# A change to a kernel

A Trainium2 kernel in Tile. Each change is traced through the code before it is run; then its result is given, and at the end why.

## The inputs

From the reference program:

~~~python
D_MODEL = 1024
BATCH = 1
SEQ = 1024
DEPTH = 1
DEC_BATCH = 8
DEC_SEQ = 1
PAST_LEN = 8192
PAGE_SIZE = 128
N_HEADS = 8
HEAD_DIM_K = 128
HEAD_DIM_V = 128
QK_DIM = N_HEADS * HEAD_DIM_K
V_DIM = N_HEADS * HEAD_DIM_V
QKV_DIM = 2 * QK_DIM + V_DIM
SHORT_CONV = 4
CHUNK = 64
CONF_DIM = D_MODEL // 2
CONF_CONV = 31
D_FF = 2816
FFN_CONV = 3
IN_COLS = QKV_DIM + V_DIM + 2 * N_HEADS + 2 * CONF_DIM + 2 * D_MODEL
NORM_EPS = 1e-6
kernel_name = "hybrid_gated_deltanet_conformer_convffn_step"
_first_inputs = setup_inputs
_narrow_inputs = setup_inputs
~~~

The reference program's inputs, by name, type and shape:

~~~text
x_prompt: float32 [1, 1024, 1024]
x_sample: float32 [8, 1, 1024]
state_delta: float32 [1, 8, 8, 128, 128]
state_qkv_conv: float32 [1, 8, 3, 3072]
state_conf_conv: float32 [1, 8, 30, 512]
state_ffn_conv: float32 [1, 8, 2, 5632]
norm_mix_w: float32 [1, 1024]
w_in: float32 [1, 1024, 7184]
conv_qkv_w: float32 [1, 4, 3072]
a_log: float32 [1, 8]
dt_bias: float32 [1, 8]
delta_norm_w: float32 [1, 128]
w_o_delta: float32 [1, 1024, 1024]
conf_conv_w: float32 [1, 31, 512]
conf_conv_b: float32 [1, 512]
conf_ln_w: float32 [1, 512]
conf_ln_b: float32 [1, 512]
w_o_conf: float32 [1, 512, 1024]
w_out: float32 [1, 1024, 1024]
norm_ffn_w: float32 [1, 1024]
w_up: float32 [1, 1024, 5632]
ffn_conv_w: float32 [1, 3, 5632]
ffn_conv_b: float32 [1, 5632]
w_down: float32 [1, 2816, 1024]
norm_final_w: float32 [1024]
~~~

## The kernel

This version passes the check below. Parts that the changes do not touch are left out, as marked.

~~~python
from contextlib import ExitStack
import numpy as np
import concourse.bass as bass
import concourse.tile as tile
from concourse import mybir
F32 = mybir.dt.float32
F32R = mybir.dt.float32r
I32 = mybir.dt.int32
AF = mybir.ActivationFunctionType
ALU = mybir.AluOpType
PSUM = bass.MemoryType.PSUM
DRAM = bass.MemoryType.DRAM
P = 128
D = 1024
KT = D // P
T = 1024
NB = 8
NT = T + NB
TH = 344
NTH = 3
NH = 8
NC = T // P
HB = 32
CONF = 512
CI = CONF // P
CW = 31
SC = 4
FF = 2816
NF = FF // P
FW = 3
EPS = 1e-6
Q = NT // 4
HB2 = 2 * Q
KH = KT // 2
FH = NF // 2
MAGIC = 1597463007.0
ZP = 3
QS = float(P) ** -0.5
C_ID = 0
C_TRI = 128
C_X0 = 256
C_MEAN = C_X0 + 256
C_N = C_MEAN + 128
C_MID = C_N
C_SUF = C_MID + 128
C_ALL = C_SUF + 128
IN_SHAPES = dict(
# ... lines 48 to 54 left out
OUT_SHAPES = dict(
# ... lines 56 to 58 left out
def body(tc, I, O):
    nc = tc.nc
    top = ExitStack()
    R = dict(reuse_waits="tile")
    def mul(out, a, b):
        nc.vector.tensor_tensor(out=out, in0=a, in1=b, op=ALU.mult)
    def add(out, a, b):
        nc.vector.tensor_tensor(out=out, in0=a, in1=b, op=ALU.add)
    def sub(out, a, b):
        nc.vector.tensor_tensor(out=out, in0=a, in1=b, op=ALU.subtract)
    def stt(out, a, s, b, op0, op1):
        nc.vector.scalar_tensor_tensor(out=out, in0=a, scalar=s, in1=b, op0=op0, op1=op1)
    def split(hi, lo, x):
        nc.scalar.copy(hi, x)
        sub(lo, x, hi.bitcast(F32))
    with top:
        top.enter_context(tc.manual_schedule(engines={mybir.EngineType.PE}))
        dram = top.enter_context(tc.tile_pool(name="dram", bufs=1, space=DRAM))
        cp = top.enter_context(tc.tile_pool(name="const", bufs=1, side="left", **R))
        wst, ast, mst = ExitStack(), ExitStack(), ExitStack()
        wp = wst.enter_context(tc.tile_pool(name="wp", bufs=2, side="left", **R))
        ap = ast.enter_context(tc.tile_pool(name="act", bufs=1, side="left", **R))
        mmp = mst.enter_context(tc.tile_pool(name="mmp", bufs=2, space=PSUM, **R))
        const = cp.tile([P, C_N], F32, name="const")
        ident = const[:, C_ID:C_ID + P]
        ones = cp.tile([P, P], F32, name="ones")
# ... lines 85 to 88 left out
        nrm = cp.tile([P, 3, KT], F32, name="nrm")
        th = [(t * TH, TH, TH if t < 2 else T - 2 * TH) for t in range(NTH)]
        def rsqrt(out, x, pool, shape, iters=3):
            t = pool.tile(shape, F32, tag="rs_t", name="rs_t")
            nc.vector.tensor_scalar(out=out.bitcast(I32), in0=x.bitcast(I32), scalar1=-0.5, scalar2=MAGIC,
                                    op0=ALU.mult, op1=ALU.add)
            for _ in range(iters):
                mul(t, out, out)
                stt(t, t, -0.5, x, ALU.mult, ALU.mult)
                stt(out, t, 1.5, out, ALU.add, ALU.mult)
# ... lines 99 to 114 left out
        def load_w(src, pool, htag="whi", ltag="wlo", bufs=3):
            kt = src.shape[1]
            hi = pool.tile([P, kt, P], F32R, tag=htag, name="whi", bufs=bufs)
            lo = pool.tile([P, kt, P], F32R, tag=ltag, name="wlo", bufs=bufs)
            return split_w(src, hi, lo)
        def split_w(src, hi, lo):
            kt = src.shape[1]
            for k in range(0, kt, 4):
                raw = wp.tile([P, 4, P], F32, tag="wraw", name="wraw")
                nc.sync.dma_start(raw, src[:, k:k + 4, :])
                nc.scalar.copy(hi[:, k:k + 4], raw)
                weng["e"].tensor_tensor(out=lo[:, k:k + 4], in0=raw, in1=hi[:, k:k + 4].bitcast(F32), op=ALU.subtract)
            return hi, lo
        def next_w():
            while wstate["i"] < wstate["n"] and len(wstate["ready"]) < 3:
                wstate["ready"].append(load_w(wlist[wstate["i"]], wp))
                wstate["i"] += 1
            return wstate["ready"].pop(0)
        bg = []
        def tick():
            for job in list(bg):
                if job["wait"] > 1:
                    job["wait"] -= 1
                    continue
                try:
                    job["wait"] = int(2 * (next(job["gen"]) or 1))
                except StopIteration:
                    job["done"] = True
                    bg.remove(job)
        def spawn(gen, wait=1):
            job = dict(gen=gen, wait=wait, done=False)
            bg.append(job)
            return job
        def finish(job):
            while not job["done"]:
                tick()
        def gemm(ps, w, rhs, kt, sel=None):
# ... lines 152 to 164 left out
        def mmtile():
            return mmp.tile([P, TH], F32, tag="mm", name="mm")
        cst = ExitStack()
        cf = cst.enter_context(tc.tile_pool(name="conf", bufs=1, side="left", **R))
        hhi = [ap.tile([P, KT, TH], F32R, tag=f"ahi{t}", name=f"hhi{t}") for t in range(NTH)]
        hlo = [ap.tile([P, KT, TH], F32R, tag=f"alo{t}", name=f"hlo{t}") for t in range(NTH)]
        def hrhs(t):
            return (lambda k: hhi[t][:, k, :]), (lambda k: hlo[t][:, k, :])
        def col_rsqrt_g(pool, ps1, ps2, acc, w, scale, wait=4, urgent=False):
# ... lines 174 to 176 left out
            r = pool.tile([P, nj], F32, tag="nrm_r", name="nrm_r", bufs=2)
            x = pool.tile([P, nj], F32, tag="nrm_x", name="nrm_x", bufs=2)
# ... lines 179 to 195 left out
        cqw = cp.tile([P, NH, 3, SC], F32, name="cqw")
        ccw = cp.tile([P, CI, CW], F32, name="ccw")
        ccv = cp.tile([P, 3, CI], F32, name="ccv")
        dnw = cp.tile([P, 1], F32, name="dnw")
        bab = cp.tile([16, 1], F32, name="bab")
        alog = cp.tile([P, NH], F32, name="alog")
        d_gc = dram.tile([2, NH * NC, P], F32, name="d_gc")
        d_dec = dram.tile([2, NB, NH], F32, name="d_dec")
        d_og = dram.tile([NH, P, T], F32, name="d_og")
        d_c = dram.tile([CI, P, T], F32, name="d_c")
        d_ga = dram.tile([KT, P, NT], F32, name="d_ga")
        d_gb = dram.tile([KT, P, NT], F32, name="d_gb")
        d_ch = dram.tile([CI, P, NT], F32, name="d_ch")
        d_vn = dram.tile([NH, NB, P], F32, name="d_vn")
        d_x1 = dram.tile([KT, P, NT], F32, name="d_x1")
        d_y = dram.tile([NF, P, NT], F32, name="d_y")
        hs = ExitStack()
        dp = hs.enter_context(tc.tile_pool(name="dp", bufs=1, side="right", **R))
        zdec = dp.tile([P, NH, NB], F32, name="zdec")
        cdec = dp.tile([P, CI, NB], F32, name="cdec")
        bdec = dp.tile([P, NB, NH], F32, name="bdec")
        adec = dp.tile([P, NB, NH], F32, name="adec")
        od = dp.tile([P, NH, NB], F32, name="od")
        ogd = dp.tile([P, NH, NB], F32, name="ogd")
        sgp = hs.enter_context(tc.tile_pool(name="sgp", bufs=4, side="right", **R))
        hstk = ExitStack()
        flags = dict()
        Xs = []
        hp = hstk.enter_context(tc.tile_pool(name="hp", bufs=1, side="right", **R))
        pst = hs.enter_context(tc.tile_pool(name="pst", bufs=3, space=PSUM, **R))
        psc = hs.enter_context(tc.tile_pool(name="psc", bufs=1, space=PSUM, **R))
        qpo = hp.tile([P, 24, SC - 1], F32, name="qpo")
        cpo = cf.tile([P, CI, CW - 1], F32, name="cpo")
        tt = hp.tile([P, NC, P], F32, name="tt")
        nc.gpsimd.memset(tt, 0.0)
        def trp():
            return pst.tile([P, 512], F32, tag="tr", name="tr")
        def load_x(t, between={}):
            t0 = t * TH
            slots = ((hp, "vs", 1), (hp, "am", 2), (hp, "vb", 1), (hp, "oo", 1)), \
                ((hp, "vT", 1), (hp, "ab", 1), (hp, "gr", 1), (hp, "Sb", 1)), \
                ((hp, "zT", 1), (hp, "am", 2), (hp, "pt", 2), (hp, "kt", 1))
            xs_ = [p.tile([P, 2, TH], F32, tag=g, name="xt", bufs=b) for p, g, b in slots[t]]
            for k in range(0, KT, 2):
                nc.sync.dma_start(xs_[k // 2], I["xT"][k:k + 2, :, t0:t0 + TH].rearrange("k p t -> p k t"))
                if k in between:
                    between[k]()
            return [xs_[k // 2][:, k % 2, :] for k in range(KT)]
        def apply1(t, xk, rb, pk=()):
            for k in range(KT):
                stt(xk[k], xk[k], nrm[:, 0, k:k + 1], rb, ALU.mult, ALU.mult)
                nc.scalar.copy(hhi[t][:, k, :], xk[k])
            for k in range(KT):
                ins = (nc.gpsimd if k in pk else nc.vector).tensor_tensor(
                    out=hlo[t][:, k, :], in0=xk[k], in1=hhi[t][:, k, :].bitcast(F32), op=ALU.subtract)
            return ins
        last = {}
        def norm1(t, xk, acc, wait):
            if wait:
                yield wait
            rb = yield from col_rsqrt_g(hp, trp, trp, acc, TH, 1.0 / D, 4, True)
            last[t] = apply1(t, xk, rb, () if t == 1 else (2, 4, 6))
        w0, w1, w2 = [[wp.tile([P, KT, P], F32R, tag=g, name=g, bufs=3) for g in ("whi", "wlo")] for _ in range(3)]
        raw0 = [wp.tile([P, 4, P], F32, tag="wraw", name="wraw") for _ in range(2)]
        raw1 = cf.tile([P, KT, P], F32, tag="cacc", name="raw1")
        raw2 = hp.tile([P, KT, P], F32, tag="kT", name="raw2", bufs=2)
        acc1, acc2 = [hp.tile([P, 2, TH], F32, tag="kT", name="accs", bufs=2)[:, i, :] for i in range(2)]
        acc0 = hp.tile([P, TH], F32, tag="xs", name="acc0")
        sqt = [hp.tile([P, TH], F32, tag="raw", name="sq", bufs=2) for _ in range(2)]
        qs = [hp.tile([P, 2, TH], F32, tag="qT", name="sq", bufs=2) for _ in range(2)]
        sqt += [qs[0][:, 0, :], qs[0][:, 1, :], qs[1][:, 0, :]]
        acc1b = qs[1][:, 1, :]
        def raw_load(i):
            return lambda: nc.sync.dma_start(raw0[i], wlist[0][:, 4 * i:4 * i + 4, :])
        def sq_add(acc, x, first, eng=nc.gpsimd):
            if first:
                nc.scalar.activation(acc, x, AF.Square)
                return
            sq = sqt.pop(0)
            sqt.append(sq)
            nc.scalar.activation(sq, x, AF.Square)
            eng.tensor_tensor(out=acc, in0=acc, in1=sq, op=ALU.add)
        def split_h(w, raw, i):
            split(w[0][:, 4 * i:4 * i + 4], w[1][:, 4 * i:4 * i + 4], raw)
        with tc.manual_schedule(engines={mybir.EngineType.DVE, mybir.EngineType.Activation}):
            dmy = hp.tile([P, 1], F32, tag="fx", name="dmy")
# ... lines 282 to 311 left out
        NG = NH * NC
        bcol = hp.tile([P, NH, NC], F32, name="bcol")
        gcc = hp.tile([P, NH, NC], F32, name="gcc")
        gam = hp.tile([P, NH, NC], F32, name="gam")
        eg = hp.tile([P, NH, NC], F32, name="eg")
        gl = hp.tile([P, NH, NC], F32, name="gl")
        def tiles3(todo):
            for t in range(NTH):
                for w, ev in todo:
                    ps = mmtile()
                    gemm(ps, w, hrhs(t), KT)
                    ev(t, ps, *th[t])
        def first_tiles(evs):
            rb0 = hp.tile([P, TH], F32, tag="zs", name="rb0")
            ws = []
            nj = {}
            def norm0():
                rb = yield from col_rsqrt_g(hp, trp, trp, acc0, TH, 1.0 / D, 4, True)
                nc.scalar.copy(rb0, rb)
            def renorm0():
                yield 6
                with tc.issue_after(last[2].ins):
                    apply1(0, x0, rb0, (2, 4, 6))
# ... lines 335 to 374 left out
        def beta_alpha(bas):
            scr = hp.tile([P, T], F32, tag="vs", name="scr")
            used = dict(n=0)
            cum = hp.tile([P, 2, P], F32, tag="kt", name="cum")
            nc.sync.dma_start(cum.rearrange("p a b -> p (a b)"), I["const"][:, C_N:C_ALL])
            mid, suf = cum[:, 0], cum[:, 1]
            def carve(*sh):
                n = int(np.prod(sh))
                o, used["n"] = used["n"], used["n"] + n
                v = scr[:, o:o + n]
                return v.rearrange("p (c e) -> p c e", e=sh[-1]) if len(sh) > 1 else v
# ... lines 386 to 443 left out
        def qkv_tile(h, j, dst, sq):
            w = cqw[:, h, j, :]
            raws = []
            def ev(t, ps, t0, n, npr):
                raw = hp.tile([P, SC - 1 + TH], F32, tag="raw", name="raw", bufs=2)
# ... lines 449 to 463 left out
        def z_tile(h, dst):
            def ev(t, ps, t0, n, npr):
                nc.scalar.activation(dst[:, t0:t0 + npr], ps[:, 0:npr], AF.Silu)
                if t == 2:
                    nc.scalar.activation(zdec[:, h, :], ps[:, npr:n], AF.Silu)
            tiles3([(next_w(), ev)])
        def glu_tiles(i):
            u = cf.tile([P, CW - 1 + T], F32, tag="u", name="u")
            stc = cf.tile([P, NB, CW], F32, tag="stc", name="stc")
# ... lines 473 to 475 left out
            def ev_b(t, ps, t0, n, npr, rb=None):
                sbs[t] = cf.tile([P, TH], F32, tag="sb", name="sb")
                if rb is not None:
                    mul(sbs[t], ps, rb)
                    ps = sbs[t]
                nc.scalar.activation(sbs[t], ps, AF.Tanh, scale=0.5)
                if rb is None:
                    nc.gpsimd.tensor_scalar(out=sbs[t], in0=sbs[t], scalar1=0.5, scalar2=0.5, op0=ALU.mult, op1=ALU.add)
            def ev_a(t, ps, t0, n, npr, rb=None):
                if rb is not None:
                    stt(sbs[t], sbs[t], 1.0, rb, ALU.add, ALU.mult)
                    stt(u[:, CW - 1 + t0:CW - 1 + t0 + npr], ps[:, 0:npr], 0.5, sbs[t][:, 0:npr], ALU.mult, ALU.mult)
                    return
                mul(u[:, CW - 1 + t0:CW - 1 + t0 + npr], ps[:, 0:npr], sbs[t][:, 0:npr])
                if t == 2:
                    mul(stc[:, :, CW - 1], ps[:, npr:n], sbs[t][:, npr:n])
# ... lines 492 to 497 left out
        def conf_conv(i, u, stc):
            nc.sync.dma_start(O["cs"][i], stc)
            acc = cf.tile([P, T], F32, tag="cacc", name="cacc")
# ... lines 501 to 511 left out
        CP = NT // 4
        def conf_norm():
            for q in range(4):
                t0 = q * CP
                c = cf.tile([P, CI, CP], F32, tag="u", name="c")
                scr = cf.tile([P, 3, CP], F32, tag="cacc", name="cscr")
# ... lines 518 to 540 left out
        def gate_ev(dst):
            def ev(t, ps, t0, n, npr):
                sg = sgp.tile([P, TH], F32, tag="sg", name="sg")
                nc.scalar.activation(sg, ps, AF.Tanh, scale=0.5)
                nc.scalar.dma_start(dst[:, t0:t0 + n], sg)
            return ev
        def gate(dst):
            tiles3([(next_w(), gate_ev(dst))])
        cs = [slice(c * P, (c + 1) * P) for c in range(NC)]
        def flip(src):
            ty = hp.tile([P, T], F32, tag="ty", name="ty")
            d_t = dram.tile([P, T], F32, tag="d_t", name="d_t", bufs=2)
            nc.vector.transpose(out=ty, in_=src.rearrange("p (c b r) -> p b c r", b=4, r=HB))
            nc.gpsimd.dma_start(d_t, ty)
            tv = hp.tile([P, T], F32, tag="ty", name="tv")
            dv = d_t.rearrange("(a r) (b x) -> b r a x", r=HB, b=4)
            for b in range(4):
                nc.gpsimd.dma_start(tv[HB * b:HB * (b + 1)].rearrange("p (a x) -> p a x", a=4), dv[b])
            return tv.rearrange("p (a c s) -> p c a s", a=4, c=NC)
        def turn(src):
            for half in range(2):
                g = trp()
                gv = g.rearrange("p (c i) -> p c i", i=P)
                for i in range(4):
                    nc.tensor.transpose(gv[:, i, :], src[:, cs[half * 4 + i]], ident)
                yield half, gv
        def sumsq(src, ss, h):
            if h in (0, NH - 1):
                for half, gv in turn(src):
                    for i in range(4):
                        c = half * 4 + i
                        jk = hp.tile([P, P], F32, tag="jk", name="jk")
# ... lines 573 to 577 left out
            for c in range(NC):
                jk = hp.tile([P, P], F32, tag="jk", name="jk")
                nc.scalar.activation(jk.rearrange("p (a s) -> p a s", a=4), tv[:, c], AF.Square,
                                     accum_out=ss[:, c:c + 1])
        def delta_a(X):
# ... lines 583 to 587 left out
            d_a = dram.tile([4, NC, HB, HB], F32, tag="d_a", name="d_a", bufs=2)
            d_x = dram.tile([HB, 4, NC, HB], F32, tag="d_x", name="d_x", bufs=2)
            gr = hp.tile([P, NC, P], F32, tag="gr", name="gr")
# ... lines 591 to 593 left out
            am = hp.tile([P, NC, P], F32, tag="am", name="am", bufs=2)
# ... lines 595 to 598 left out
            pt = hp.tile([P, NC, P], F32, tag="pt", name="pt", bufs=2)
# ... lines 600 to 603 left out
            ss = hp.tile([P, NC], F32, tag="ss", name="ss")
            for half in range(2):
# ... lines 606 to 610 left out
                for i in range(4):
                    c = half * 4 + i
                    jk = hp.tile([P, P], F32, tag="jk", name="jk")
# ... lines 614 to 617 left out
            rk = hp.tile([P, NC], F32, tag="rk", name="rk")
            sc = hp.tile([P, 4, NC], F32, tag="sc", name="sc", bufs=2)
# ... lines 620 to 633 left out
            ab = hp.tile([P, HB, HB], F32, tag="ab", name="ab")
# ... lines 635 to 637 left out
            xx = hp.tile([P, HB, 8], F32, tag="xx", name="xx")
            nc.gpsimd.tensor_copy(xx.rearrange("p i s -> p (i s)"), X0c)
            yield 4
            tmp = hp.tile([P, HB, 8], F32, tag="xt", name="xt")
# ... lines 642 to 648 left out
            xr = hp.tile([P, 8, HB], F32, tag="xt", name="xr")
# ... lines 650 to 652 left out
            dt = hp.tile([P, NC, HB], F32, tag="dt", name="dt")
# ... lines 654 to 658 left out
        def delta_q(X):
# ... lines 660 to 664 left out
            gr2 = hp.tile([P, NC, P], F32, tag="gr", name="gr2")
# ... lines 666 to 676 left out
            ss = hp.tile([P, NC], F32, tag="ss", name="ss")
# ... lines 678 to 681 left out
        def delta_b(X):
# ... lines 683 to 687 left out
            kt = hp.tile([P, NC, P], F32, tag="kt", name="kt")
            vs = hp.tile([P, NC, P], F32, tag="vs", name="vs")
# ... lines 690 to 712 left out
            zs = hp.tile([P, NC, HB], F32, tag="zs", name="zs")
            xs = hp.tile([P, NC, HB], F32, tag="xs", name="xs")
# ... lines 715 to 722 left out
            yield 2
            tp_ = trp()
            tv = tp_[:, 0:256].rearrange("p (c i) -> p c i", i=HB)
            for c in range(NC):
                for e in ev:
                    nc.tensor.matmul(tv[e, c, :], xs[e, c, :], zs[e, c, :], start=True, stop=True)
            with tc.high_priority():
                for e, o in zip(ev, odd):
                    nc.scalar.copy(tt[e, :, o], tv[e])
            yield 2
            t1p = trp()
            t1v = t1p.rearrange("p (c i) -> p c i", i=64)
            z2p = trp()
            z2v = z2p.rearrange("p (c i) -> p c i", i=64)
            for c in range(NC):
                nc.tensor.transpose(t1v[0:64, c, :], tt[0:64, c, 0:64], ident[0:64, 0:64])
            for c in range(NC):
                nc.tensor.matmul(z2v[0:64, c, :], am[64:128, c, 0:64], tt[64:128, c, 64:128], start=True, stop=True)
            t1 = hp.tile([64, NC, 64], F32, tag="zs", name="t1")
            z2 = hp.tile([64, NC, 64], F32, tag="xs", name="z2")
            with tc.high_priority():
                nc.scalar.copy(t1, t1v[0:64])
                nc.scalar.activation(z2, z2v[0:64], AF.Copy, scale=-1.0)
            yield 2
            t2p = trp()
            t2v = t2p.rearrange("p (c i) -> p c i", i=64)
            for c in range(NC):
                nc.tensor.matmul(t2v[0:64, c, :], t1[:, c, :], z2[:, c, :], start=True, stop=True)
            with tc.high_priority():
                nc.scalar.copy(tt[0:64, :, 64:128], t2v[0:64])
            X["merged"] = True
            yield 2
            while h > 0 and not Xs[h - 1].get("free"):
                yield
            S = None
            oo = hp.tile([P, NC, P], F32, tag="oo", name="oo")
            ms = hp.tile([P, NC], F32, tag="ms", name="ms", bufs=2)
            for c in range(NC):
                if c > 0:
                    pk = psc.tile([P, P], F32, tag="ch", name="pk")
                    nc.tensor.matmul(pk, kT[:, cs[c]], S, start=True, stop=True)
                    with tc.high_priority():
                        stt(vs[:, c, :], pk, nc1g[:, c:c + 1], vs[:, c, :], ALU.mult, ALU.add)
                    yield 1.5
                pv = psc.tile([P, P], F32, tag="ch", name="pv")
                nc.tensor.matmul(pv, tt[:, c, :], vs[:, c, :], start=True, stop=True)
                vn = hp.tile([P, P], F32, tag="vn", name="vn", bufs=2)
                with tc.high_priority():
                    nc.scalar.copy(vn, pv)
                po = psc.tile([P, P], F32, tag="o", name="po")
                if c > 0:
                    nc.tensor.matmul(po, qT[:, cs[c]], S, start=True, stop=False)
                yield 1
                psS = psc.tile([P, P], F32, tag="S", name="psS")
                nc.tensor.matmul(psS, kt[:, c, :], vn, start=True, stop=True)
                Sn = hp.tile([P, P], F32, tag="S", name="S", bufs=2)
                with tc.high_priority():
                    if c > 0:
                        stt(Sn, S, gl[:, h, c:c + 1], psS, ALU.mult, ALU.add)
                    else:
                        nc.vector.tensor_copy(Sn, psS)
                nc.tensor.matmul(po, pt[:, c, :], vn, start=c == 0, stop=True)
                S = Sn
                nc.scalar.activation(oo[:, c, :], po, AF.Square, accum_out=ms[:, c:c + 1])
                nc.scalar.copy(oo[:, c, :], po)
                yield 1.5 if c else 2
            nc.sync.dma_start(O["dp"][:, h, :], S)
            X.update(oo=oo, ms=ms, chained=True)
            X["fin"] = spawn(delta_c(X))
        def delta_c(X):
            h, oo, ms, rqs = X["h"], X["oo"], X["ms"], X["sc"][3]
            while h == NH - 1 and oglo[h] is None:
                yield
            f = hp.tile([P, NC], F32, tag="f", name="f", bufs=2)
            x = hp.tile([P, NC], F32, tag="fx", name="fx")
            stt(x, ms, 1.0 / P, rqs, ALU.mult, ALU.add)
            rsqrt(f, x, hp, [P, NC])
            yield 6
            while "zT" not in X:
                yield
            zT = X["zT"]
# ... lines 804 to 806 left out
            if 0 < h < NH - 1:
# ... lines 808 to 810 left out
                yield 4
                zv = zT.rearrange("p (c b r) -> p b c r", b=4, r=HB)
                for b in range(4):
                    stt(zv[:, b], tv[:, :, b], dnw, zv[:, b], ALU.mult, ALU.mult)
# ... lines 815 to 818 left out
            for qr in range(4):
                g = trp()[:, 0:256]
                gv = g.rearrange("p (c i) -> p c i", i=P)
                for i in range(2):
                    c = qr * 2 + i
                    nc.tensor.transpose(gv[:, i, :], oo[:, c, :], ident)
                og = oo[:, 2 * qr:2 * qr + 2, :].rearrange("p c i -> p (c i)")
                sl = slice(256 * qr, 256 * qr + 256)
                stt(og, g, dnw, zT[:, sl], ALU.mult, ALU.mult)
                if h == NH - 1:
# ... lines 829 to 833 left out
        def decode(h, sq_):
            nc.sync.dma_start(O["qs"][h], sq_)
            Sb = hp.tile([P, NB, P], F32, tag="Sb", name="Sb")
            nc.sync.dma_start(Sb, I["sdel"][h])
            qd = hp.tile([P, 3, NB], F32, tag="qd", name="qd")
            pr = hp.tile([P, 3, NB, SC], F32, tag="prd", name="prd")
            for j in range(3):
                mul(pr[:, j], sq_[:, j], cqw[:, h, j, :].unsqueeze(1).to_broadcast([P, NB, SC]))
            nc.vector.tensor_reduce(out=qd, in_=pr, op=ALU.add, axis=mybir.AxisListType.X)
            nc.scalar.activation(qd, qd, AF.Silu)
            kq = hp.tile([P, 2, NB], F32, tag="kq", name="kq")
            s2 = hp.tile([P, 2, NB], F32, tag="s2", name="s2")
            r = hp.tile([P, 16], F32, tag="rd", name="rd")
            nc.scalar.activation(s2, qd[:, 0:2, :], AF.Square)
            yield 8
            ps = trp()
            nc.tensor.matmul(ps[:, 0:16], ones, s2.rearrange("p a b -> p (a b)"), start=True, stop=True)
            x = hp.tile([P, 16], F32, tag="xd", name="xd")
            nc.vector.tensor_scalar(out=x, in0=ps[:, 0:16], scalar1=EPS, scalar2=None, op0=ALU.add)
            rsqrt(r, x, hp, [P, 16])
            mul(kq[:, 0], qd[:, 1, :], r[:, NB:16])
            stt(kq[:, 1], qd[:, 0, :], QS, r[:, 0:NB], ALU.mult, ALU.mult)
            dk = hp.tile([P, NB], F32, tag="dk", name="dk")
            mul(dk, kq[:, 0], kq[:, 1])
            yield 10
            ps = trp()
            nc.tensor.matmul(ps[:, 0:NB], ones, dk, start=True, stop=True)
            up = ps[:, 16:32].rearrange("p (b j) -> p b j", j=2)
            for b in range(NB):
                yield
                nc.tensor.matmul(up[:, b, :], Sb[:, b, :], kq[:, :, b], start=True, stop=True)
            vn = hp.tile([P, NB], F32, tag="vnd", name="vnd")
            t2 = hp.tile([P, NB], F32, tag="t2d", name="t2d")
            mul(vn, up[:, :, 0], adec[:, :, h])
            sub(vn, qd[:, 2, :], vn)
            mul(vn, vn, bdec[:, :, h])
            mul(t2, up[:, :, 1], adec[:, :, h])
            mul(od[:, h, :], ps[:, 0:NB], vn)
            add(od[:, h, :], od[:, h, :], t2)
            yield 4
            vp = trp()
            nc.tensor.transpose(vp[0:NB, 0:P], vn, ident)
            vr = hp.tile([NB, P], F32, tag="ol", name="vr")
            nc.scalar.copy(vr, vp[0:NB, 0:P])
            nc.sync.dma_start(d_vn[h], vr)
            vb = hp.tile([P, NB, P], F32, tag="vb", name="vb")
            nc.sync.dma_start(vb.rearrange("p h v -> p (h v)"),
                              d_vn[h].rearrange("h v -> (h v)").unsqueeze(0).broadcast_to([P, NB * P]))
            yield 14
            for b in range(NB):
                yield
                nc.scalar.activation(vb[:, b, :], vb[:, b, :], AF.Copy, scale=kq[:, 0, b:b + 1])
                stt(Sb[:, b, :], Sb[:, b, :], adec[:, b, h:h + 1], vb[:, b, :], ALU.mult, ALU.add)
            nc.sync.dma_start(O["ds"][h], Sb)
            Xs[h]["dec"] = True
        def decode_end():
            X = Xs[NH - 1]
            while not ("dec" in X and "merged" in X and "zd" in X):
                yield
            so = hp.tile([P, NH, NB], F32, tag="xx", name="so")
            nc.scalar.activation(so, od, AF.Square)
            yield 3
            ps3 = trp()
            nc.tensor.matmul(ps3[:, 0:64], ones, so.rearrange("p a b -> p (a b)"), start=True, stop=True)
            x2 = hp.tile([P, 64], F32, tag="xt", name="x2")
            r2 = hp.tile([P, NH, NB], F32, tag="dt", name="r2")
            nc.vector.tensor_scalar(out=x2, in0=ps3[:, 0:64], scalar1=1.0 / P, scalar2=EPS, op0=ALU.mult, op1=ALU.add)
            rsqrt(r2.rearrange("p a b -> p (a b)"), x2, hp, [P, 64])
            mul(od, od, r2)
            stt(ogd, od, dnw, zdec, ALU.mult, ALU.mult)
            flags["ogd"] = True
        oghi, oglo = [None] * NH, [None] * NH
        def og_split(h):
            for o in (0, 512):
                v = oglo[h][:, o:o + 512]
                nc.scalar.copy(oghi[h][:, o:o + 512], v.bitcast(F32))
                sub(v, v.bitcast(F32), oghi[h][:, o:o + 512].bitcast(F32))
        def og_load():
            slots = (("Sb", "vb"), ("kT", "am"), ("qT", "pt"), ("gr", "ab"), ("am", "vT"), ("kt", "vs"), ("tt", "kT"),
                     ("qT", "pt"))
            X, W = Xs[NH - 1], Xs[NH - 2]
            ready = (lambda: "dec" in X, lambda: "chained" in W, lambda: "chained" in W,
                     lambda: "qdone" in X and "dt" in X, lambda: "merged" in X) + (lambda: "chained" in X,) * 3
            for h in range(NH):
                while not ready[h]():
                    yield
                for i, og in enumerate((oghi, oglo)):
                    g = slots[h][i]
                    og[h] = hp.tile([P, NT], F32R, tag=g, name="og", bufs=dict(kT=2, qT=2, pt=2, am=2).get(g, 1))
# ... lines 923 to 925 left out
                if h > 0:
                    og_split(h - 1)
            while "ogd" not in flags:
                yield
            for h in range(NH):
# ... lines 931 to 933 left out
        def chain_b():
            for h in range(NH):
                while len(Xs) <= h:
                    yield
                yield from delta_b(Xs[h])
        def wait_x(h, key):
            while h >= 0 and key not in Xs[h]:
                tick()
        gdst = [d[m] for d in (d_ga, d_gb) for m in range(KT)]
        def z_next(h):
            wait_x(h - 1, "done")
            zT = hp.tile([P, T], F32, tag="zT", name="zT")
            z_tile(h, zT)
            Xs[h]["zT"] = zT
        conv = None
        bas = hp.tile([16, NT], F32, tag="pt", name="bas", bufs=2)
        def ev_ba(t, ps, t0, n, npr, rb=None):
            d, src = bas[:, t0:t0 + n], ps[0:16, :]
            if rb is not None:
                mul(d, src, rb[0:16])
                src = d
            nc.scalar.activation(d, src, AF.Identity, bias=bab)
            if t == NTH - 1:
                jb.append(spawn(beta_alpha(bas)))
        for h in range(NH):
# ... lines 959 to 970 left out
            sq_ = hp.tile([P, 3, NB, SC], F32, tag="stq", name="stq", bufs=2)
            nc.sync.dma_start(sq_, I["sqkv"][h])
            wait_x(h - 2, "chained")
            kT = hp.tile([P, T], F32, tag="kT", name="kT", bufs=2)
            qkv_tile(h, 1, kT, sq_)
            X = dict(h=h, kT=kT)
            ja = spawn(delta_a(X))
            wait_x(h - 2, "chained")
            qT = hp.tile([P, T], F32, tag="qT", name="qT", bufs=2)
# ... lines 980 to 982 left out
            vT = hp.tile([P, T], F32, tag="vT", name="vT")
            qkv_tile(h, 2, vT, sq_)
            X["vT"] = vT
            spawn(delta_q(X))
            Xs.append(X)
            spawn(decode(h, sq_))
        nc.sync.dma_start(O["qp"], qpo)
# ... lines 990 to 993 left out
        def conf_tail():
            while not conv["done"]:
                yield
            yield from conf_norm()
# ... lines 998 to 1006 left out
        def mview(i, b, k, sl):
            return mt[i, b][k // 2][:, k % 2, sl]
        c0st = ExitStack()
        chi, clo = [None] * NTH, [None] * NTH
        def split_c(t):
            for k in range(CI):
                split(chi[t][k], clo[t][k], clo[t][k].bitcast(F32))
        def load_c0():
            pool = c0st.enter_context(tc.tile_pool(name="c0", bufs=1, side="left", **R))
            for v, nm in ((chi, "chi"), (clo, "clo")):
                ct = pool.tile([P, CI, TH], F32R, name=nm)
                v[0] = [ct[:, k, :] for k in range(CI)]
            nc.sync.dma_start(ct.bitcast(F32), d_ch[:, :, 0:TH].rearrange("i p t -> p i t"))
            split_c(0)
        def load_c(t):
            for v, og in ((chi, oghi), (clo, oglo)):
                v[t] = [og[k][:, 0:TH] for k in range(CI * (t - 1), CI * t)]
            for k in range(CI):
                nc.sync.dma_start(clo[t][k].bitcast(F32), d_ch[k, :, t * TH:(t + 1) * TH])
        for m in range(KT):
            w = next_w()
            for t, (t0, n, npr) in enumerate(th):
                sa = sgp.tile([P, TH], F32, tag="sg", name="sga")
# ... lines 1030 to 1039 left out
            if m == KT - 2:
# ... lines 1041 to 1043 left out
                mp1 = wst.enter_context(tc.tile_pool(name="mrg1", bufs=1, side="left", **R))
                mp0 = m0st.enter_context(tc.tile_pool(name="mrg0", bufs=1, side="left", **R))
                for i, v in ((0, "h"), (1, "l")):
                    mt[i, 1] = [mp1.tile([P, 2, HB2], F32R, tag=f"m{v}{k}", name=f"m{v}1") for k in range(KH)]
                    mt[i, 0] = [mp0.tile([P, 2, HB2], F32R, tag=f"m{v}{k}", name=f"m{v}0") for k in range(KH)]
                load_c0()
        sas = (("raw", 2), ("zs", 1), ("raw", 2), ("xs", 1))
        for m in range(KT):
            w = next_w()
            for t, (t0, n, npr) in enumerate(th):
                sg = sgp.tile([P, TH], F32, tag="sg", name="sgb")
                nc.sync.dma_start(sg, d_gb[m, :, t0:t0 + TH])
                g, bufs = sas[(NTH * m + t) % 4]
                sa = hp.tile([P, TH], F32, tag=g, name="sa", bufs=bufs)
# ... lines 1058 to 1074 left out
        tp0 = fst.enter_context(tc.tile_pool(name="tp0", bufs=1, side="right", **R))
        tmpp = fst.enter_context(tc.tile_pool(name="tmpp", bufs=1, side="right", **R))
        xp1 = nst.enter_context(tc.tile_pool(name="xp1", bufs=1, side="right", **R))
        nsp = nst.enter_context(tc.tile_pool(name="nsp", bufs=1, side="right", **R))
        xst = ExitStack()
        xp0 = xst.enter_context(tc.tile_pool(name="xp0", bufs=1, side="right", **R))
        pwst = ExitStack()
        pw = pwst.enter_context(tc.tile_pool(name="pw", bufs=3, space=PSUM, **R))
        psn2 = pst2.enter_context(tc.tile_pool(name="psn2", bufs=1, space=PSUM, **R))
        xpool = [xp0, xp1]
        ORD = (("a11", "b11"), ("s2", "t2"), ("a12", "b21"), ("s3", "t3"), ("s1", "t1"), ("a22", "t4"), ("s4", "n22"))
        mk = {}
        def slot(b, v, nm, n, w, name):
            if b == 0:
                return tp0.tile([P, n, w], F32R, tag=f"{v}_{nm}", name=name)
            i = [o for _, o in ORD].index(nm)
            if i < 3:
                return wp.tile([P, n, w], F32R, tag="whi" if v == "h" else "wlo", name=name, bufs=3)
            return mp1.tile([P, n, w], F32R, tag=f"m{v}{i - 3}", name=name)
        That, Tlot = [{}, {}], [{}, {}]
        X = [None] * 2
        nacc = {}
        def norm_ps():
            v = psn2.tile([P, 2, 512], F32, tag="nrm", name="nrm_b").rearrange("p a b -> p (a b)")
            return (lambda: v[:, 640:645]), (lambda: v)
        def sq_acc(pool, t, src, m, w):
            if m == 0:
                nacc[t] = pool.tile([P, w], F32, tag="nacc", name="nacc", bufs=1)
                nc.scalar.activation(nacc[t], src, AF.Square)
            else:
                sq = pool.tile([P, w], F32, tag="nsq", name="nsq", bufs=2)
                nc.scalar.activation(sq, src, AF.Square)
                add(nacc[t], nacc[t], sq)
        def combos(b, apply):
            x = X[b]
            def put(nm, k2, hi_src, scale, lo_fn):
                if k2 == 0:
                    That[b][nm] = slot(b, "h", nm, KH, Q, f"h_{nm}")
                    Tlot[b][nm] = slot(b, "l", nm, KH, Q, f"l_{nm}")
                h, l = [v[b][nm][:, 2 * k2:2 * k2 + 2, :] for v in (That, Tlot)]
                if scale is None:
                    nc.scalar.copy(h, hi_src)
                    sub(l, hi_src, h.bitcast(F32))
                else:
                    nc.scalar.activation(h, hi_src, AF.Copy, scale=scale)
                    stt(l, hi_src, scale, h.bitcast(F32), ALU.mult, ALU.subtract)
# ... lines 1121 to 1130 left out
            for k2 in range(2):
                apply((KH + 2 * k2, KH + 2 * k2 + 1))
                sub(q[0, 0, k2], q[0, 1, k2], q[0, 0, k2])
                t2.append(tmpp.tile([P, 2, Q], F32, tag="ttmp", name="t2", bufs=2))
# ... lines 1135 to 1152 left out
        def norm2(b):
            yield 3
            p1, p2 = norm_ps()
            rb = yield from col_rsqrt_g(nsp, p1, p2, nacc[b], HB2, 1.0 / D)
            def apply(ks):
                for k in ks:
                    stt(X[b][:, k, :], X[b][:, k, :], nrm[:, 1, k:k + 1], rb, ALU.mult, ALU.mult)
            yield from combos(b, apply)
        wo = {}
        def load_wo(i):
            if i < 2 * KT:
                wo[i] = load_w(I["wout"][i % KT], wp)
# ... lines 1165 to 1170 left out
        def raw_tile(n, name):
            rawn["i"] += 1
            if rawn["i"] % 5 < 2:
                return wp.tile([P, n, P], F32, tag="wraw", name=name)
            return up_.tile([P, n, P], F32, tag="raw", name=name, bufs=3)
        def get_raw(f):
            if f > NF:
                return
            for nm, i, h in (("a11", 1, 0), ("a21", 0, 0), ("a22", 0, 1), ("a12", 1, 1)):
                r = raw_tile(KH, "raw")
                nc.sync.dma_start(r, I["wup"][2 * (f % NF) + i][:, KH * h:KH * h + KH, :])
                raws[f, nm] = r
        def get_sum(f, nm):
            if (f, nm) not in sums:
                s_ = up_.tile([P, KH, P], F32, tag=nm, name=nm, bufs=1)
                x, y = dict(s1=("a21", "a22"), s3=("a11", "a21"), s2=("s1", "a11"), s4=("s2", "a12"))[nm]
                add(s_, (raws.get((f, x)) if x[0] == "a" else sums[f, x]), raws[f, y])
                sums[f, nm] = s_
            return sums[f, nm]
        def get_wq(f, j):
# ... lines 1191 to 1199 left out
            h = up_.tile([P, KH, P], F32R, tag="uhi", name="uhi", bufs=7)
            l = up_.tile([P, KH, P], F32R, tag="ulo", name="ulo", bufs=7)
# ... lines 1202 to 1205 left out
        for b in range(2):
            X[b] = xpool[b].tile([P, KT, HB2], F32, name=f"x{b}")
            for m in range(KT):
# ... lines 1209 to 1220 left out
                ps = pw.tile([P, 2, 512], F32, tag="mm", name="mm")
# ... lines 1222 to 1229 left out
                if b == 1 and m == KT - 5:
                    finish(n2j[0])
                    xst.close()
                    up_ = ust.enter_context(tc.tile_pool(name="upw", bufs=1, side="left", **R))
# ... lines 1234 to 1237 left out
        def prod(f, j, z, bs, start, stop):
            wh, wl = wq[f, j]
            nm = ORD[j][1]
            for b in bs:
                n = 0
                for k in range(KH):
                    for w, r in ((wh, That), (wl, That), (wh, Tlot)):
                        nc.tensor.matmul(z[:, b, 0:Q], w[:, k, :], r[b][nm][:, k, :], start=start and n == 0,
                                         stop=n == 3 * KH - 1, skip_group_check=True)
                        n += 1
                        if n % 4 == 0:
                            tick()
        get_raw(1)
        pt_ = tmpp
        def small(f):
            return [pt_.tile([P, 2, Q], F32, tag=g, name=g, bufs=1) for g in ("p1s", "u2", "u3")]
        alt = dict(i=0, pool=None)
        def ptile():
            alt["i"] += 1
            if alt["pool"] is not None and alt["i"] % 4 == 0:
                return alt["pool"].tile([P, 2, 512], F32, tag="mm", name="mm")
            return pw.tile([P, 2, 512], F32, tag="mm", name="mm")
        fp_ = None
        def views(raw):
            return raw[:, FW - 1:FW - 1 + NT].rearrange("p (b h c) -> p b h c", b=2, h=2)
        class Tile_:
            pass
        def begin(f):
            u = Tile_()
            u.f, u.x, u.y, u.z, u.o = f, ptile(), ptile(), ptile(), 0
            u.p1s, u.u2, u.u3 = small(f)
            return u
        def outs(u):
            u.rg = fp_.tile([P, FW - 1 + NT], F32, tag="rg", name="rg")
            u.rv = fp_.tile([P, FW - 1 + NT], F32, tag="rv", name="rv")
            nc.gpsimd.memset(u.rg[:, 0:FW - 1], 0.0)
            nc.gpsimd.memset(u.rv[:, 0:FW - 1], 0.0)
            u.vg, u.vv = views(u.rg), views(u.rv)
        halo = {}
        def outs_half(u, b):
            for i, v, w in ((0, "rg", "vg"), (1, "rv", "vv")):
                r = tmpp.tile([P, FW - 1 + HB2], F32, tag=f"{v}h", name=v)
                if b == 0:
                    nc.gpsimd.memset(r[:, 0:FW - 1], 0.0)
                    halo[i] = tmpp.tile([P, FW - 1], F32, tag=f"halo{i}", name="halo")
                else:
                    nc.gpsimd.tensor_copy(r[:, 0:FW - 1], halo[i])
                setattr(u, v, r)
                setattr(u, w, r[:, FW - 1:].rearrange("p (b h c) -> p b h c", b=1, h=2))
            u.o = -b
        def e_p1(u, so, s):
            nc.scalar.copy(u.p1s[:, s, :], u.x[:, s, 0:Q])
        def e_u2(u, so, s):
            sub(u.u2[:, s, :], u.y[:, s, 0:Q], u.p1s[:, s, :])
        def e_c11(u, so, s):
            nc.scalar.copy(u.vv[:, so, 0, :], u.x[:, s, 0:Q])
        def e_u3(u, so, s):
            sub(u.u3[:, s, :], u.y[:, s, 0:Q], u.p1s[:, s, :])
        def e_c22(u, so, s):
            add(u.vg[:, so, 1, :], u.z[:, s, 0:Q], u.u3[:, s, :])
        def e_c21(u, so, s):
            sub(u.vg[:, so, 0, :], u.y[:, s, 0:Q], u.p1s[:, s, :])
        def e_c12(u, so, s):
            stt(u.vv[:, so, 1, :], u.z[:, s, 0:Q], -1.0, u.u2[:, s, :], ALU.mult, ALU.subtract)
        EV = (e_p1, e_u2, e_c11, e_u3, e_c22, e_c21, e_c12)
        DST = ("x", "y", "x", "y", "z", "y", "z")
        FIRST = (True, True, False, False, True, False, False)
        LAST = (False, False, True, False, False, True, True)
        def stage(u, j, bs, ev=True):
            prod(u.f, j, getattr(u, DST[j]), bs, FIRST[j], LAST[j])
            if ev:
                with tc.high_priority():
                    EV[j](u, slice(u.o + bs[0], u.o + bs[-1] + 1), slice(bs[0], bs[-1] + 1))
        def taps(i, raw, acc, n, last=True):
            nc.scalar.activation(acc, raw[:, FW - 1:FW - 1 + n], AF.Identity, bias=cfb[:, i:i + 1], scale=cfw[:, i, 2:3])
            for j in (1, 0):
                stt(acc, raw[:, j:j + n], cfw[:, i, j:j + 1], acc, ALU.mult, ALU.add)
            if last:
                nc.gpsimd.tensor_copy(fpo[:, i, :], raw[:, n:n + FW - 1])
                nc.scalar.copy(stf[:, i, :, FW - 1], raw[:, FW - 1 + n:FW - 1 + n + NB])
            else:
                nc.gpsimd.tensor_copy(halo[i], raw[:, n:n + FW - 1])
        def activate(u, t0=0, t1=T):
            f, n = u.f % NF, t1 - t0
            ag = fp_.tile([P, NT], F32, tag="ag", name="ag")[:, 0:n]
            av = fp_.tile([P, NT], F32, tag="av", name="av", bufs=2)[:, 0:n]
            taps(2 * f, u.rg, ag, n, t1 == T)
            nc.scalar.activation(ag, ag, AF.Silu)
            taps(2 * f + 1, u.rv, av, n, t1 == T)
            mul(av, av, ag)
            nc.sync.dma_start(d_y[f, :, t0:t1], av)
# ... lines 1329 to 1345 left out
        alt["pool"] = pwst.enter_context(tc.tile_pool(name="pw2", bufs=1, space=PSUM, **R))
        alt["i"] = 3
        fp_ = fst.enter_context(tc.tile_pool(name="ffn", bufs=1, side="right", **R))
        stf = fp_.tile([P, 2 * NF, NB, FW], F32, name="stf")
        cfw = fp_.tile([P, 2 * NF, FW], F32, name="cfw")
        cfb = fp_.tile([P, 2 * NF], F32, name="cfb")
        fpo = fp_.tile([P, 2 * NF, FW - 1], F32, name="fpo")
# ... lines 1353 to 1366 left out
        slots = [(b, nm) for b in range(2) for _, nm in ORD]
        yt, wdt = {}, {}
        def load_y(t, c):
            b, nm = slots[(8 * t + c) % 14]
            n = min(3, NF - 3 * c)
            yh, yl = slot(b, "h", nm, n, TH, "yh"), slot(b, "l", nm, n, TH, "yl")
            raw = yl.bitcast(F32)
            nc.sync.dma_start(raw, d_y[3 * c:3 * c + n, :, t * TH:(t + 1) * TH].rearrange("f p t -> p f t"))
            nc.scalar.copy(yh, raw)
            sub(yl, raw, yh.bitcast(F32))
            yt[t, c] = (yh, yl)
        LAG = 3
# ... lines 1379 to 1386 left out
        def load_d():
            if not wseq:
                return
            t, m, c = wseq.pop(0)
            n = min(KH, NF - KH * c)
            raw = raw_tile(n, "draw")
            nc.sync.dma_start(raw, I["wdn"][m][:, KH * c:KH * c + n, :])
            wh = up_.tile([P, n, P], F32R, tag="uhi", name="wdh", bufs=7)
            wl = up_.tile([P, n, P], F32R, tag="ulo", name="wdl", bufs=7)
            split(wh, wl, raw)
            wdt[t, m, c] = (wh, wl)
# ... lines 1398 to 1415 left out
        def decode():
            nc.sync.dma_start(O["fp"], fpo)
            nc.sync.dma_start(O["fs"], stf)
            pr = fp_.tile([P, 2 * NF, NB, FW], F32, tag="rg", name="fpr")
            mul(pr, stf, cfw.unsqueeze(2).to_broadcast([P, 2 * NF, NB, FW]))
            dacc = fp_.tile([P, 2 * NF, NB], F32, tag="ag", name="dacc")
            nc.vector.tensor_reduce(out=dacc, in_=pr, op=ALU.add, axis=mybir.AxisListType.X)
            add(dacc, dacc, cfb.unsqueeze(2).to_broadcast([P, 2 * NF, NB]))
            dv = dacc.rearrange("p (f g) b -> p f g b", g=2)
            yd = fp_.tile([P, NF, NB], F32, tag="rv", name="yd")
            nc.scalar.activation(yd, dv[:, :, 0, :], AF.Silu)
            mul(yd, yd, dv[:, :, 1, :])
            nc.sync.dma_start(d_y[:, :, T:NT].rearrange("f p b -> p f b"), yd)
        pwst.close()
        mm2 = fst.enter_context(tc.tile_pool(name="mm2", bufs=6, space=PSUM, **R))
        psn3 = fst.enter_context(tc.tile_pool(name="psn3", bufs=1, space=PSUM, **R))
        XN = (("av", 2), ("av", 2), ("ag", 1), ("rv", 1), ("rg", 1))
        xn = {}
        def xn_(t, m):
            i = 3 * t + m // 3
            if (t, m // 3) not in xn:
                tag, bufs = XN[i % 5]
                xn[t, m // 3] = fp_.tile([P, 3, TH], F32, tag=tag, name="xn", bufs=bufs)
            return xn[t, m // 3][:, m % 3, :]
        def sq_acc2(t, src, m):
            if m == 0:
                nacc[t] = tmpp.tile([P, TH], F32, tag="p1s", name="nacc", bufs=1)
                nc.scalar.activation(nacc[t], src, AF.Square)
            else:
                sq = tmpp.tile([P, TH], F32, tag=("u2", "u3")[m % 2], name="nsq", bufs=1)
                nc.scalar.activation(sq, src, AF.Square)
                add(nacc[t], nacc[t], sq)
        def final(t):
            t0, n, _ = th[t]
            yield 1
            v = psn3.tile([P, 2, 512], F32, tag="nrm", name="nrm_b")
            rb = yield from col_rsqrt_g(tmpp, lambda: v[:, 1, 0:3], lambda: v[:, 0, :], nacc[t], TH, 1.0 / D, 2)
            for m in range(KT):
                stt(xn_(t, m), xn_(t, m), nrm[:, 2, m:m + 1], rb, ALU.mult, ALU.mult)
                nc.sync.dma_start(O["y"][m, :, t0:t0 + n], xn_(t, m))
                if t < 2:
                    yield 0.5
        chain, fj = {}, None
        for i, (t, m, h) in enumerate(seq):
            t0 = t * TH
            if h == 0:
                chain[t, m] = mm2.tile([P, TH], F32, tag="mm", name="mm")
            if h == 1:
                xs = tmpp.tile([P, TH], F32, tag="ttmp", name="xs", bufs=2)
# ... lines 1465 to 1517 left out
    def tiles(w):
        k, m = w.shape
        return np.ascontiguousarray(w.reshape(k // P, P, m // P, P).transpose(2, 1, 0, 3))
    def chan(v):
        return np.moveaxis(v.reshape(v.shape[:-1] + (-1, P)), -1, 0)
# ... lines 1523 to 1525 left out
    up = a["w_up"][0].reshape(D, 2, NF, P).transpose(0, 2, 1, 3).reshape(D, 2 * FF)
    def pair(v):
        return v.reshape(v.shape[:-1] + (2, NF, P)).swapaxes(-3, -2).reshape(v.shape)
    def pad(v):
        return np.concatenate([v, np.zeros(v.shape[:-1] + (1,), np.float32)], -1)
# ... lines 1531 to 1553 left out
    def rows(v):
        return np.moveaxis(v, 0, -1)
    def unpair(v):
        return v.reshape(v.shape[:-1] + (NF, 2, P)).swapaxes(-3, -2).reshape(v.shape)
    def pstate(v):
        x = v.transpose(2, 1, 0)
        return x.reshape(1, 1, x.shape[0], -1)
    def sstate(v):
        x = v[:, :, :, 1:].transpose(2, 3, 1, 0)
        return x.reshape(1, x.shape[0], x.shape[1], -1)
# ... lines 1564 to 1574 left out
def kernel(**inputs):
    import concourse.bacc as _bacc
    from concourse.bass_utils import run_bass_kernel_spmd as _run
    arrays = _layout(inputs)
    nc = _bacc.Bacc("TRN2", target_bir_lowering=False, num_devices=1)
    ins = {k: nc.dram_tensor("in_" + k, a.shape, F32, kind="ExternalInput").ap() for k, a in arrays.items()}
    outs = {k: nc.dram_tensor("out_" + k, s, F32, kind="ExternalOutput").ap() for k, s in OUT_SHAPES.items()}
    with tile.TileContext(nc) as tc:
        body(tc, ins, outs)
    r = _run(nc, [{"in_" + k: a for k, a in arrays.items()}], core_ids=[0])
    return _unlayout({k: r.results[0]["out_" + k] for k in OUT_SHAPES})
~~~

## The check

Each version is built for the chip and then run in the instruction-level simulator with its race detector on. The run must end, and the outputs must be finite and agree with the reference within bounds. A version can fail by a data race, a semaphore race, a deadlock, NaN or inf, wrong values, a read of memory that it has not written, or a refusal by the build. The simulator fills memory that was never written with NaN and refuses most reads of bytes that still belong to an earlier tile. Tile gives a tile its slot at its first write; tiles of one tag take their slots in the order in which the code first writes them, while other ready work may be reordered; a deadlock over slots is found when the kernel is built.

## Change 1, to the kernel above

~~~diff
--- before.py
+++ after.py
@@ -833,6 +833,8 @@
             X["free"] = X["done"] = True
         def decode(h, sq_):
             nc.sync.dma_start(O["qs"][h], sq_)
+            while h > 0 and "dec" not in Xs[h - 1]:
+                yield
             Sb = hp.tile([P, NB, P], F32, tag="Sb", name="Sb")
             nc.sync.dma_start(Sb, I["sdel"][h])
             qd = hp.tile([P, 3, NB], F32, tag="qd", name="qd")
@@ -841,34 +843,47 @@
                 mul(pr[:, j], sq_[:, j], cqw[:, h, j, :].unsqueeze(1).to_broadcast([P, NB, SC]))
             nc.vector.tensor_reduce(out=qd, in_=pr, op=ALU.add, axis=mybir.AxisListType.X)
             nc.scalar.activation(qd, qd, AF.Silu)
+            s2 = hp.tile([P, 3, NB], F32, tag="s2", name="s2")
+            r = hp.tile([P, 16], F32, tag="rd", name="rd")
+            nc.scalar.activation(s2[:, 0:2], qd[:, 0:2, :], AF.Square)
+            mul(s2[:, 2], qd[:, 0, :], qd[:, 1, :])
+            yield 8
+            kw = hp.tile([P, 4, P], F32, tag="vb", name="kw")
+            kqz = kw[:, 0:2].rearrange("p a (b j) -> p (a b) j", j=HB)
+            nc.gpsimd.memset(kw[:, 0:2], 0.0)
             kq = hp.tile([P, 2, NB], F32, tag="kq", name="kq")
-            s2 = hp.tile([P, 2, NB], F32, tag="s2", name="s2")
-            r = hp.tile([P, 16], F32, tag="rd", name="rd")
-            nc.scalar.activation(s2, qd[:, 0:2, :], AF.Square)
-            yield 8
             ps = trp()
-            nc.tensor.matmul(ps[:, 0:16], ones, s2.rearrange("p a b -> p (a b)"), start=True, stop=True)
+            nc.tensor.matmul(ps[:, 0:24], ones, s2.rearrange("p a b -> p (a b)"), start=True, stop=True)
             x = hp.tile([P, 16], F32, tag="xd", name="xd")
             nc.vector.tensor_scalar(out=x, in0=ps[:, 0:16], scalar1=EPS, scalar2=None, op0=ALU.add)
             rsqrt(r, x, hp, [P, 16])
             mul(kq[:, 0], qd[:, 1, :], r[:, NB:16])
             stt(kq[:, 1], qd[:, 0, :], QS, r[:, 0:NB], ALU.mult, ALU.mult)
             dk = hp.tile([P, NB], F32, tag="dk", name="dk")
-            mul(dk, kq[:, 0], kq[:, 1])
+            mul(dk, r[:, NB:16], r[:, 0:NB])
+            stt(dk, ps[:, 16:24], QS, dk, ALU.mult, ALU.mult)
+            nc.gpsimd.tensor_copy(kqz[:, :, 0:2], kq.rearrange("p j b -> p b j"))
             yield 10
             ps = trp()
-            nc.tensor.matmul(ps[:, 0:NB], ones, dk, start=True, stop=True)
-            up = ps[:, 16:32].rearrange("p (b j) -> p b j", j=2)
+            uv = ps[:, 0:2 * P].rearrange("p (a v) -> p a v", v=P)
             for b in range(NB):
-                yield
-                nc.tensor.matmul(up[:, b, :], Sb[:, b, :], kq[:, :, b], start=True, stop=True)
+                g = slice(HB * (b % 4), HB * (b % 4) + HB)
+                nc.tensor.matmul(uv[g, b // 4, :], kqz[:, b, :], Sb[:, b, :], start=True, stop=True,
+                                 skip_group_check=True)
+            us = kw[:, 2:4]
+            nc.scalar.copy(us, uv)
+            yield 4
+            ps = trp()
+            for a in range(2):
+                nc.tensor.matmul(ps[:, 8 * a:8 * a + 8], us[:, a, :], ident.rearrange("p (g x) -> p g x", x=HB)[:, :, 0:2], start=True, stop=True)
+            up = ps[:, 0:16].rearrange("p (b j) -> p b j", j=2)
             vn = hp.tile([P, NB], F32, tag="vnd", name="vnd")
             t2 = hp.tile([P, NB], F32, tag="t2d", name="t2d")
             mul(vn, up[:, :, 0], adec[:, :, h])
             sub(vn, qd[:, 2, :], vn)
             mul(vn, vn, bdec[:, :, h])
             mul(t2, up[:, :, 1], adec[:, :, h])
-            mul(od[:, h, :], ps[:, 0:NB], vn)
+            mul(od[:, h, :], dk, vn)
             add(od[:, h, :], od[:, h, :], t2)
             yield 4
             vp = trp()
~~~

### Trace

1. Hunks in order.
   - Hunk 1 makes `decode(h)` wait for `"dec"` in `Xs[h - 1]`, after the `O["qs"]` DMA and before `Sb`.
   - `s2` grows from [P,2,8] to [P,3,8], with row 2 = q·k elementwise.
   - `kw` [P,4,128] takes tag `vb`. Its rows 0:2 become `kqz` [P,8,32], zeroed and then filled; rows 2:4 are `us`.
   - The ones-matmul widens to 24 columns, and `dk` comes from column 16:24.
   - The eight 2-column matmuls become eight 32-row matmuls into `uv`. A copy to `us` and two selector matmuls into a new `trp()` tile follow.
   - `od` is made from `dk` instead of `ps[:, 0:NB]`.

2. Can the new wait hang? The main loop runs `Xs.append(X)` before `spawn(decode(h, sq_))`, so `Xs[h - 1]` exists. For h=0 there is no wait; h=1 waits for `Xs[h]["dec"] = True` of head 0, which head 0 reaches with only fixed yields. The h=7 case follows by the same chain, and `decode_end` and `og_load` poll `"dec"` only on head 7. No waiter feeds back into an earlier decode.

3. Does the wait stretch the life of `sq_` (`stq`, bufs=2)? `sq_(h)` is read by `mul(pr[:, j], sq_...)` after the wait, and `sq_(h+2)` is first written two heads later. `tick` turns a yield v into int(2v) ticks. The new decode spends 16+20+8+8+28 plus 8 plain yields of 2, so 96. The old one spent 16+20+8+28 plus two sets of eight yields, 104. One decode is thus shorter than before. Ticks per head depend on `gemm` (left out), though heads are also held by `wait_x(h - 2, "chained")`, whose chunks alone cost 6+7·8=62 ticks. Suppose `pr(h)` is traced after the next `stq` write: it needs `prd`, hence the reduce of h-1, hence `qd` free from h-2. That needs PE work of decode h-2, which is traced before decode h-1 even starts. A PE cycle would require decode to lag about four heads. The printed lines give no such lag.

4. Tag `vb`, one slot. Order within head h: `kw(h)` memset, then `vb(h)` DMA after the `vp` transpose. Next comes `kw(h+1)`, which the new wait puts after the last `stt(Sb...)` of head h. The wait forbids `kw(1)` being written between `kw(0)` and `vb(0)`. `vb(h)` needs the last reader of `kw(h)`, the two selector matmuls, which are traced on PE before `vp`. `kw(h+1)` needs the readers of `vb(h)`, which depend on the earlier-traced `vp(h)`. There is no cycle. The first user, `load_x(0)`, holds `x0`; `renorm0` reads it in head 0, before decode(0) on the printed structure (the rest of `first_tiles` is left out). The last user, `og_load`, waits for `"dec" in X`. The tag's size is 4096 B from `vb`, and `kw` needs 2048 B.

5. `kqz`: `kw[:, 0:2]` has strides a=128, b=32, so `(a b)` merges to 8 blocks of 32. The copy source `kq.rearrange("p j b -> p b j")` is [P,8,2], as is the destination. Memset and copy are both on GpSimd with the same partitions per core, and neither touches PSUM. All 256 columns are written before any matmul reads them.

6. The ones-matmul: `s2` columns are 0:8 q², 8:16 k², 16:24 qk, and all three rows are written. `x` uses 0:16. `dk` = r_k·r_q, then (Σqk)·QS·dk. The old form was Σ(k·r_k)(q·QS·r_q), the same number. The `stt` has one PSUM input and one SBUF input, within the VectorE limit. `s2` grows by 32 B, too small to sum.

7. `uv` matmuls: lhsT `kqz[:, b, :]` is [128,32], rhs `Sb[:, b, :]` is [128,128], output 32 partitions × 128.
   - b=0 goes to partitions 0:32, a=0.
   - b=3 goes to 96:128, a=0.
   - b=4 goes to 0:32, a=1.
   - b=7 goes to 96:128, a=1.
   
   The output begins at a multiple of 32, which the Trainium skill's tensor engine page makes the column tile. All eight use the full K=128, so no two different row tiles share the bank. Does b=4's `start=True` harm b=0? The skill's PSUM page says first_mm clears bits of the bank in that quadrant, not data, and b=0 is already a complete one-matmul group. The data stands.

8. `nc.scalar.copy(us, uv)` reads 128 partitions × 256 columns. Are all written? Four quadrants times 32 output rows gives 128, for both values of a. Rows 2..31 of each quadrant are zero since `kqz` columns 2..31 are zero and `Sb` is loaded by `nc.sync.dma_start(Sb, I["sdel"][h])`. No NaN enters the next contraction, where every partition counts.

9. Selector matmuls: `ident` as [P,4,32], columns 0:2, gives [128,4,2], picking rows 32g+j. Output column 8a+2g+j equals `us[32g+j, a, v]`. With b=4a+g the column is 2b+j, exactly `"p (b j)"`, j=2. Check b=5: a=1, g=1, column 10+j, correct. j=0 is k·S and j=1 is q·S, as the uses in `vn` and `t2` need. The output is 2-D with 8 columns and the moving operand is 4×2: counts agree. Whether the builder also wants equal dimension lists is not shown, and remains a small doubt. The stride-32 SBUF read is legal.

10. PSUM slots: `pst` has three, and decode now takes four tiles in turn. The first is read by `x` and `dk`, traced before the second. The second is read by the copy, traced at once, and the third by `vn` and `t2`, before `vp`. None is held while PE needs a later one, so manual PE order cannot lock. The old second tile's column 0:8 read is gone with its matmul.

11. Removed yields within the eight matmuls carried no dependency. `kq` is still written before `scale=kq[:, 0, b:b + 1]`, and `dk` (one buffer) is rewritten by head h+1 only after head h is traced. The final update of `Sb` follows its matmul reads by tracked access.

12. Weighing: no certain fault. The riskiest new access is `kw` sharing the single `vb` slot with the later `vb` tile; `while h > 0 and "dec" not in Xs[h - 1]` closes it. Leftover doubts are the 4×2 operand shape and unseen tick pacing. The forecast is that the version should pass.

Verdict before the run: it passes the check (chance of passing: 82 in 100).

### Result

The version passed the check. It also gave the right result on a Trainium2 chip.

## Why change 1 passed

A near version deadlocked:

~~~text
DeadlockException: Deadlock detected!
Tile nrm_x_11069 (needed by I-11070, InstMemset from kernel.py::179) is waiting for a slot of tag 'nrm_x' (without tag= or offset=, a tile's tag is its name) of pool 'conf' (bufs=2); all of that tag's slots are held by nrm_x_10132, nrm_x_10602.
Tile Sb_2225 (needed by I-2226, InstDMACopy from kernel.py::839) is waiting for a slot of tag 'Sb' (without tag= or offset=, a tile's tag is its name) of pool 'hp' (bufs=1); all of that tag's slots are held by Sb_1181.
[cut]
~~~

From that version to this one:

~~~diff
--- before.py
+++ after.py
@@ -852,5 +852,5 @@
             kqz = kw[:, 0:2].rearrange("p a (b j) -> p (a b) j", j=HB)
             nc.gpsimd.memset(kw[:, 0:2], 0.0)
-            kq = kqz.rearrange("p b j -> p j b")
+            kq = hp.tile([P, 2, NB], F32, tag="kq", name="kq")
             ps = trp()
             nc.tensor.matmul(ps[:, 0:24], ones, s2.rearrange("p a b -> p (a b)"), start=True, stop=True)
@@ -863,4 +863,5 @@
             mul(dk, r[:, NB:16], r[:, 0:NB])
             stt(dk, ps[:, 16:24], QS, dk, ALU.mult, ALU.mult)
+            nc.gpsimd.tensor_copy(kqz[:, :, 0:2], kq.rearrange("p j b -> p b j"))
             yield 10
             ps = trp()
~~~

The easiest place to break is the one-buffer tag `vb`, which `kw` and the later tile `vb` share within one head. `vb` can get the slot only after every reader of `kw` is done. In this version `kq = hp.tile([P, 2, NB], F32, tag="kq", name="kq")` has its own bytes, and `nc.gpsimd.tensor_copy(kqz[:, :, 0:2], ...)` carries them into `kw`. The last readers of `kw` are then the two selector matmuls on `us`, before `vb` is written.

In the near version `kq` was a view of `kqz`, hence of `kw`. The loop's `scale=kq[:, 0, b:b + 1]` made `kw` live until activations that read and write `vb`: `vb` waits for `kw`, and `kw` for work that needs `vb`. The message prints `Sb_2225` waiting while `Sb_1181` holds the tag. `Sb_1181` is last used by the `stt` with `vb` and the store to `O["ds"]`, so it likely never came free for that reason; the `vb` pair is not in the uncut part. The `nrm_x` entry is likely downstream. The rule, from the code's tags and the stated slot rule, is that a slot frees only after its tile's last reader. The chip run also gave the right result.

The trace in hindsight. Step 4 decided it: the last readers of `kw(h)` are "the two selector matmuls". It did not say that this rests on `kq` being a separate tile; step 11 mentions `scale=kq[:, 0, b:b + 1]` without linking it to the slot.

Step 12 is false in "`while h > 0 and "dec" not in Xs[h - 1]` closes it". That line orders heads only; the near version's diff leaves it untouched, and it deadlocked.

Step 4 is false in "The tag's size is 4096 B": `og_load` puts a [P, NT] tile there, 1032·4 = 4128 B. `kw` at 2048 B still fits.

Step 3's tick pacing rested on the left-out `gemm` and a guessed lag; step 4's first user rested on left-out `first_tiles`. The pass settles both doubts, and step 9's operand shape.

To carry over. When a scratch tile is put in a one-buffer tag that a later tile of the same routine uses, follow every view of the scratch to its last read. If that read is in an instruction that also needs the later tile, the two deadlock; giving such a value its own tile, as here, removes that.
